# A change to a kernel

A Trainium2 kernel in Tile for eight cores. Each change is traced through the code before it is run; then its result is given, and at the end why.

## The inputs

From the reference program:

~~~python
D_MODEL = 2048
BATCH = 1
SEQ = 256
DEPTH = 1
HEAD_DIM = 128
NSA_HEADS = 8
NSA_KV = 2
NSA_WIDTH = NSA_HEADS * HEAD_DIM
DSA_HEADS = 8
DSA_KV = 2
DSA_WIDTH = DSA_HEADS * HEAD_DIM
CMP_LEN = 32
CMP_STRIDE = 16
CMP_HIDDEN = 256
SEL_BLOCK = 64
SEL_TOPN = 16
WINDOW = 512
IDX_HEADS = 16
IDX_DIM = 64
DSA_TOPK_MAX = 256
PLE_DIM = 256
Q_BLOCK = 128
EPS = 1e-6
NEG = -1e30
FORCE_SCORE = 1e4
IN_SPLITS = (
    NSA_HEADS * HEAD_DIM,
    NSA_KV * HEAD_DIM,
    NSA_KV * HEAD_DIM,
    NSA_KV * HEAD_DIM,
    NSA_KV * HEAD_DIM,
    NSA_KV * HEAD_DIM,
    NSA_KV * HEAD_DIM,
    NSA_HEADS * 3,
    NSA_WIDTH,
    DSA_HEADS * HEAD_DIM,
    DSA_KV * HEAD_DIM,
    DSA_KV * HEAD_DIM,
    IDX_HEADS * IDX_DIM,
    IDX_DIM,
    IDX_HEADS,
    DSA_WIDTH,
    D_MODEL,
    D_MODEL,
)
IN_WIDTH = sum(IN_SPLITS)
kernel_name = "hybrid_nsa_dsa_gated_merge"
_drawn_inputs = setup_float32
def setup_float32(seed: int = 0) -> dict:
    key = jax.random.key(0)
    ks = jax.random.split(key, 24)
    L = DEPTH
    def nrm(k, shape, scale):
        return jax.random.normal(k, shape, jnp.float32) * scale
    def gain(k, shape):
        return 1.0 + 0.01 * jax.random.normal(k, shape, jnp.float32)
    return {
        "x": nrm(ks[0], (BATCH, SEQ, D_MODEL), 1.0),
        "p": nrm(ks[1], (DEPTH, BATCH, SEQ, PLE_DIM), 1.0),
        "norm_g": gain(ks[2], (L, D_MODEL)),
        "w_in": nrm(ks[3], (L, D_MODEL, IN_WIDTH), D_MODEL ** -0.5),
        "nsa_q_g": gain(ks[4], (L, HEAD_DIM)),
        "nsa_kc_g": gain(ks[5], (L, HEAD_DIM)),
        "nsa_ks_g": gain(ks[6], (L, HEAD_DIM)),
        "nsa_kw_g": gain(ks[7], (L, HEAD_DIM)),
        "cmp_pe_k": nrm(ks[8], (L, CMP_LEN, HEAD_DIM), 0.1),
        "cmp_w1_k": nrm(ks[9], (L, CMP_LEN * HEAD_DIM, CMP_HIDDEN), (CMP_LEN * HEAD_DIM) ** -0.5),
        "cmp_w2_k": nrm(ks[10], (L, CMP_HIDDEN, HEAD_DIM), CMP_HIDDEN ** -0.5),
        "cmp_pe_v": nrm(ks[11], (L, CMP_LEN, HEAD_DIM), 0.1),
        "cmp_w1_v": nrm(ks[12], (L, CMP_LEN * HEAD_DIM, CMP_HIDDEN), (CMP_LEN * HEAD_DIM) ** -0.5),
        "cmp_w2_v": nrm(ks[13], (L, CMP_HIDDEN, HEAD_DIM), CMP_HIDDEN ** -0.5),
        "dsa_q_g": gain(ks[14], (L, HEAD_DIM)),
        "dsa_k_g": gain(ks[15], (L, HEAD_DIM)),
        "w_up_nsa": nrm(ks[16], (L, NSA_WIDTH, D_MODEL), NSA_WIDTH ** -0.5),
        "w_up_dsa": nrm(ks[17], (L, DSA_WIDTH, D_MODEL), DSA_WIDTH ** -0.5),
        "w_out": nrm(ks[18], (L, D_MODEL, D_MODEL), D_MODEL ** -0.5),
        "ple_norm_g": gain(ks[19], (L, D_MODEL)),
        "w_ple_gate": nrm(ks[20], (L, D_MODEL, D_MODEL), D_MODEL ** -0.5),
        "w_ple_proj": nrm(ks[21], (L, PLE_DIM, D_MODEL), PLE_DIM ** -0.5),
    }
def setup_float32(seed=0):
    import zlib
    import numpy as np
    out = dict(_drawn_inputs(seed))
    spreads = {}
    factors = {'norm_g': 3.732,
     'nsa_q_g': 8.0,
     'nsa_kc_g': 36.139,
     'nsa_ks_g': 8.0,
     'nsa_kw_g': 8.0,
     'cmp_pe_k': 8.0,
     'cmp_w1_k': 2.778,
     'cmp_w2_k': 2.702,
     'cmp_pe_v': 6.647,
     'dsa_q_g': 8.0,
     'dsa_k_g': 8.0,
     'ple_norm_g': 64.0}
    for name, (base, spread) in spreads.items():
        noise = np.random.default_rng([zlib.crc32(name.encode()), seed]).standard_normal(out[name].shape)
        drawn = base * np.exp(spread * noise) if base else spread * noise
        out[name] = __import__('jax').numpy.asarray(drawn.astype(out[name].dtype))
    for name, factor in factors.items():
        out[name] = (out[name] * factor).astype(out[name].dtype)
    return out
def setup_inputs():
    return {k: jnp.asarray(v).astype(jnp.bfloat16) for k, v in setup_float32(0).items()}
~~~

## The kernel

This version passes the check below. Parts that the changes do not touch are left out, as marked.

~~~python
import numpy as np
import ml_dtypes
import concourse.bass as bass
from concourse import mybir
F32 = mybir.dt.float32
BF = mybir.dt.bfloat16
FR = mybir.dt.float32r
ACT = mybir.ActivationFunctionType
ALU = mybir.AluOpType
AX = mybir.AxisListType
EIGHT = ("core_a", "core_b", "hbm")
QUAD = ("core_a", "hbm")
GROUPS = [list(range(8))]
EPS = 1e-6
NEG = -1e30
def input_shard_spec():
    return {
        "w_up_nsa": (None, None, EIGHT),
        "w_up_dsa": (None, None, EIGHT),
        "w_out": (None, None, EIGHT),
        "w_ple_gate": (None, None, EIGHT),
        "w_ple_proj": (None, None, EIGHT),
# ... lines 23 to 28 left out
OFF = {}
# ... lines 30 to 73 left out
def kernel(tc, ins, outs):
# ... lines 75 to 77 left out
    NT = tb.shape[2]
# ... lines 79 to 87 left out
    pid = nc.sync.partition_id()
    x = ins["x"][0]
    w_in = ins["w_in"][0]
    V, A, P = nc.vector, nc.scalar, nc.gpsimd
    SYNC = mybir.DependencyInfo(mybir.DependencyClass.Sync, mybir.DependencyReason.DATA)
    with (
        tc.sbuf_pool(name="sb", bufs=1) as sb,
        tc.sbuf_pool(name="tmp", bufs=2) as tmp,
        tc.psum_pool(name="ps", bufs=2) as psp,
        tc.manual_schedule(),
    ):
        share = {"wOPG": "xr", "wM1": "x_sb", "wZ": "KVS", "zzs": "SCS", "zth": "HDS"}
        def S(name, shape, dt=F32):
            return sb.tile(shape, dt, name=name, tag=share.get(name, name))
        def tp(shape, dt, name):
            return psp.tile(shape, dt, name=name, tag="tp", bufs=2)
        def pj(shape, name, dt=F32):
            return psp.tile(shape, dt, name=name, tag="pj", bufs=3)
        def mgp(shape, name, dt=F32):
            return psp.tile(shape, dt, name=name, tag="mg", bufs=1)
        def scp(shape, name, dt=F32):
            return psp.tile(shape, dt, name=name, tag="sc", bufs=2)
        held = [None]
        def load(dst, src, eng=None):
            i = (eng or nc.sync).dma_start(out=dst, in_=src)
            if eng is None and held[0] is not None:
                tc.add_manual_dep(i.ins, held[0].ins.name, SYNC, reason="behind a send")
            return i
        def cast(eng, dst, src):
            if eng is A:
                eng.copy(dst, src)
            else:
                eng.tensor_copy(dst, src)
        warm = S("warm", [128, 1])
        V.memset(warm[:], 0.0)
        A.activation(warm[:], warm[:], ACT.Exp)
        ones_b = S("ones_b", [128, 1], BF)
        V.memset(ones_b[:], 1.0)
        onesf = S("onesf", [128, 128])
        V.memset(onesf[:], 1.0)
        nhalf = S("nhalf", [128, 4])
        V.memset(nhalf[:], -0.5)
        scr = S("scr", [1, 8])
        wz = S("wz", [128, 256], BF)
        P.memset(wz[:], 0.0)
        def warmup(n):
            wp = tp([128, 256], F32, "wp")
            for _ in range(n):
                nc.tensor.matmul(wp[:], lhsT=wz[:, 0:128], rhs=wz[:], start=True, stop=True)
        warmup(14)
        x_sb = S("x_sb", [128, 2, 2048], BF)
        idb = S("idb", [128, 128], BF)
        idf = S("idf", [128, 128])
        vec = S("vec", [16, 128], BF)
        vec2 = S("vec2", [24, 128], BF)
        T = S("T", [128, NT])
        cmk = S("cmk", [32, 256])
        bia = S("bia", [128, 544], BF)
        xs = S("xs", [128, 2, 256], BF)
        pl = S("pl", [128, 2, 256], BF)
        def tcol(k):
            lo, hi = OFF[k]
            return T[:, lo:hi]
# ... lines 151 to 153 left out
        A.dma_start(out=idb[:], in_=d_idb[:, :])
        A.dma_start(out=vec[0:16, :], in_=ins["norm_g"][0].rearrange("(k p) -> k p", p=128))
        A.copy(idf[:], idb[:])
        for j, nm in enumerate(["nsa_q_g", "nsa_kc_g", "nsa_ks_g", "nsa_kw_g", "dsa_q_g", "dsa_k_g"]):
            load(vec2[j:1 + j, :], ins[nm][:, :], P)
        load(vec2[6:8, :], ins["ple_norm_g"][0].rearrange("(k p) -> k p", p=128), A)
        load(vec2[8:16, :], ins["cmp_pe_k"][0], A)
        load(vec2[16:24, :], ins["cmp_pe_v"][0], A)
        pix = S("pix", [24, 384], BF)
        def wsrc(off, n, k0, k1):
            return w_in[k0 * 128:k1 * 128, bass.ds(off, n)].rearrange("(k p) c -> p k c", p=128)
        def stage(off, n, k0, k1):
            t = sb.tile([128, k1 - k0, n], BF, name="st", tag="st", bufs=6)
            load(t[:], wsrc(off, n, k0, k1))
            return t
        def wload(t, nm, parts=1):
            src = ins[nm][0].rearrange("(k p) c -> p k c", p=128)
            st = src.shape[1] // parts
            for i in range(parts):
                load(t[:, i * st:(i + 1) * st, :], src[:, i * st:(i + 1) * st, :])
            return t
        wM = [S("wM1", [128, 16, 256], BF), S("wM2", [128, 16, 256], BF)]
        def mload(j, i):
            load(wM[j][:, 8 * i:8 * i + 8, :], wsrc((7272, 9320)[j] + pid * 256, 256, 8 * i, 8 * i + 8))
        wIK = S("wIK", [128, 16, 80], BF)
        iqs = []
        for i in range(2):
            load(wIK[:, 8 * i:8 * i + 8, :], wsrc(6168, 80, 8 * i, 8 * i + 8))
            for k in (8 * i, 8 * i + 4):
                iqs.append(stage(5144 + pid * 128, 128, k, k + 4))
        load(T[:], d_tb[bass.ds(pid, 1), :, :].rearrange("o p c -> (o p) c"))
        kvoff = 1024 + pid * 256 + (pid // 6) * 2072
# ... lines 186 to 191 left out
        load(cmk[:], d_cm[bass.ds(pid, 1), :, :].rearrange("o p c -> (o p) c"))
        wPP = S("wPP", [128, 2, 256], BF)
        w1 = [S("w1k", [128, 8, 256], BF), S("w1v", [128, 8, 256], BF)]
        def w1load(j):
            load(w1[j][:], ins["cmp_w1_" + "kv"[j]][0].rearrange("(l p) h -> p l h", p=128))
        KVS = S("KVS", [128, 8, 2, 128], FR)
        KVR = S("KVR", [128, 8, 2, 128], FR)
        SCS = S("SCS", [128, 2, 256], FR)
        SCR = S("SCR", [128, 2, 256], FR)
        MBS = S("MBS", [32, 256], BF)
        MB = S("MB", [128, 2, 256], BF)
        HDS = S("HDS", [128, 8, 64])
        HDR = S("HDR", [128, 8, 64])
        OS = [S("OS0", [128, 256], BF), S("OS1", [128, 256], BF)]
        OG = [S("OG0", [128, 8, 256], BF), S("OG1", [128, 8, 256], BF)]
        YS = [S("YS0", [128, 256], BF), S("YS1", [128, 256], BF)]
        YG = [S("YG0", [128, 8, 256], BF), S("YG1", [128, 8, 256], BF)]
        HS = [S("HS0", [128, 256], BF), S("HS1", [128, 256], BF)]
        HG = OG
        QS = S("QS", [1, 256], FR)
        QG = S("QG", [8, 256], FR)
        FS = [S("FS0", [128, 256], BF), S("FS1", [128, 256], BF)]
        FG = YG
        couts = [KVR, SCR, MB, HDR, *OG, *YG, QG]
        with tc.collective(replica_groups=GROUPS, shared_outs=[t[:] for t in couts], sems=len(couts) + 4) as cc:
            semq = list(cc.sems)
            ngate = [0]
            def send(dst, src, gate=False, **kw):
                sem = semq.pop()
                inc = cc.remote_dma_broadcast_einops(dst[:], src, remote_sem=sem, **kw)
                if gate:
                    n = ngate[0]
                    ngate[0] += 1
                    held[0] = P.memset(scr[:, n:n + 1], 0.0)
                cc.wait_inc(sem, inc, acquire=[dst[:]])
            idb2 = S("idb2", [128, 128], BF)
            P.tensor_scalar(idb2[:], idb[:], 2.0, None, ALU.mult)
            idbh = S("idbh", [128, 128], BF)
            P.tensor_scalar(idbh[:], idb[:], 0.5, None, ALU.mult)
            G = S("G", [128, 40])
            gq = S("gq", [128, 4])
            vp = tp([128, 16], BF, "vp")
            nc.tensor.transpose(vp[:], vec[:], idb[0:16, 0:16])
            V.tensor_copy(G[:, 0:16], vp[:])
            def ring(name, dt=FR):
                return sb.tile([128, 16 if dt == BF else 8, 264], dt, name=name, tag="wr", bufs=3)
            xr = S("xr", [128, 16, 256], FR)
            xh = S("xh", [128, 16, 256], BF)
            for k4 in range(4):
                xp = pj([128, 4, 256], "xp", BF)
                for j in range(4):
                    k = k4 * 4 + j
                    for a in range(2):
                        nc.tensor.transpose(xp[:, j, a * 128:(a + 1) * 128], x_sb[:, a, k * 128:(k + 1) * 128], idb[:])
                for j in range(4):
                    k = k4 * 4 + j
                    if k4 % 2 == 0:
                        A.activation(xr[:, k, :], xp[:, j, :], ACT.Copy, scale=G[:, k:k + 1])
                    else:
                        V.tensor_scalar(xr[:, k, :], xp[:, j, :], G[:, k:k + 1], None, ALU.mult)
                    if k in (12, 13):
                        cast(V, WA[0][:, 4 * k - 48:4 * k - 44, 0:128], iqs[k - 12][:])
                    if k == 7:
                        WA = [ring("WA"), ring("WA")]
# ... lines 256 to 259 left out
            def square(eng, i, a):
                xc = x_sb[:, a, i * 1024:(i + 1) * 1024]
                if eng is A:
                    junk = tmp.tile([128, 1024], BF, name="junk", bufs=1)
                    A.activation(junk[:], xc, ACT.Square, accum_out=ssq4[:, a, i:i + 1])
                else:
                    junkv = KVS[:, 0:2, :, :].rearrange("p s a d -> p (s a d)").bitcast(BF)
                    V.scalar_tensor_tensor(junkv, xc, 1.0, xc, ALU.mult, ALU.mult, accum_out=ssq4[:, a, i:i + 1])
            P.memset(SCS[:, 0, 128:256].bitcast(F32), 0.0)
            onesr = S("onesr", [128, 128], FR)
            P.tensor_copy(onesr[:], onesf[:])
            vp2 = tp([128, 24], BF, "vp2")
            nc.tensor.transpose(vp2[:], vec2[:], idb[0:24, 0:24])
            cast(P, WA[1][:, :, 128:208], wIK[:, 8:16, :])
# ... lines 274 to 280 left out
            ms = S("ms", [128, 2])
            V.tensor_tensor(ms[:], ssq4[:, :, 0], ssq4[:, :, 1], ALU.add)
            V.tensor_scalar(ms[:], ms[:], 1.0 / 2048, EPS, ALU.mult, ALU.add)
            rstd = S("rstd", [128, 2])
            P.tensor_tensor(rstd[:], ms[:], nhalf[:, 0:2], ALU.pow)
            WK = [ring("WK"), ring("WK")]
            cast(V, WK[0][:, 0:4, 0:256], kvs[0][:])
            idn = S("idn", [128, 2, 128], FR)
            A.activation(idn[:, 0, :], idf[:], ACT.Copy, scale=tcol("nsa"))
            A.activation(idn[:, 1, :], idf[:], ACT.Copy, scale=tcol("dsa"))
            idd = S("idd", [128, 128], BF)
            A.activation(idd[:], idb[:], ACT.Copy, scale=tcol("dsa"))
            def nat(ps, W, k0, k1, n=256, major=False):
                ka = [(k, a) for k in range(k0, k1) for a in range(2)]
                for k, a in sorted(ka, key=lambda v: v[1]) if major else ka:
                    nc.tensor.matmul(ps[a][:], lhsT=xr[:, k, a * 128:(a + 1) * 128], rhs=W[k // 8][:, k % 8, 0:n],
                                     start=(k == 0), stop=(k == 15))
            def both(pool, name):
                ps = pool([128, 2, 256], name)
                return ps
            def trn(ps, W, k0, k1, cs=(0, 1), zero=True):
                for c in cs:
                    for k in range(k0, k1):
                        nc.tensor.matmul(ps[:, c, :], lhsT=W[:, k, c * 128:(c + 1) * 128], rhs=xh[:, k, :], start=(k == 0 and (c == 0 or not zero)), stop=(k == 15 and (c == 1 or not zero)))
            warmup(10)
            pas = [pj([128, 256], "pA") for a in range(2)]
            nat(pas, WA, 0, 4)
            nat(pas, WA, 4, 8)
            nat(pas, WA, 8, 12)
            nat(pas, WA, 12, 16, major=True)
            cast(P, WK[0][:, 4:8, 0:256], kvs[1][:])
            cast(P, WK[1][:, 0:4, 0:256], kvs[2][:])
            TR = S("TR", [128, 384], FR)
# ... lines 314 to 319 left out
            ikd = [pas[a][:, 128:192].unsqueeze(1).to_broadcast([128, 2, 64]) for a in range(2)]
            A.copy(iqn[:, 0, :], pas[0][:, 0:128])
            V.tensor_scalar(ikn[:, 0, :, :], ikd[0], rstd[:, 0:1], None, ALU.mult)
            A.copy(iqn[:, 1, :], pas[1][:, 0:128])
            V.tensor_scalar(ikn[:, 1, :, :], ikd[1], rstd[:, 1:2], None, ALU.mult)
            kvp = [pj([128, 256], "pB"), mgp([128, 256], "pB")]
            nat(kvp, WK, 0, 1)
            iqT = S("iqT", [128, 256], FR)
# ... lines 328 to 333 left out
            def headw(a):
                for j in range(2):
                    t2 = tmp.tile([128, 16], F32, name="t2")
                    lo = OFF["iwh"][0] + 16 * j
                    V.scalar_tensor_tensor(t2[:], pas[a][:, 192:208], 1.0, T[:, lo:lo + 16], ALU.mult, ALU.mult, accum_out=iwn[:, a, j:j + 1])
# ... lines 339 to 343 left out
            WQ = [ring("WQ"), ring("WQ")]
# ... lines 345 to 351 left out
            for a in range(2):
                nk = 128 * (a + 1)
                t4 = tmp.tile([128, 256], F32, name="t4")
                A.activation(t4[:, 0:nk], isc[a][1][:, 0:nk], ACT.Relu)
                t3 = tmp.tile([128, 256], F32, name="t3")
# ... lines 357 to 383 left out
            for a in range(2):
                for g in range(2):
                    junk2 = tmp.tile([128, 128], BF, name="junk2")
# ... lines 387 to 393 left out
            def topk(n):
                for _ in range(n):
                    m8 = tmp.tile([32, 8], F32, name="m8")
                    V.max(m8[:], wk[:])
                    V.match_replace(wk[:], m8[:], wk[:], -3e38)
# ... lines 399 to 432 left out
            for a in range(2):
                for j in range(2):
                    junk2 = tmp.tile([128, 128], BF, name="junk2")
# ... lines 436 to 460 left out
            class Soft:
                def __init__(self, b, j):
                    self.j, self.kTt, self.gate = j, kT[b], gv[:, :, j, 1 + b]
                def scores(self, extra=None):
                    self.sp = scp([128, 512], "ssc")
                    for a in range(2):
                        dst = self.sp[:, a * 256:a * 256 + 256]
                        nk = 128 * (a + 1)
                        nc.tensor.matmul(dst, lhsT=idh[self.j][:], rhs=bia[:, a * 256:a * 256 + 256], start=True, stop=False)
                        nc.tensor.matmul(dst, lhsT=qT[:, self.j, a * 128:(a + 1) * 128], rhs=self.kTt[:], start=False, stop=extra is None)
                        if extra is not None:
                            nc.tensor.matmul(dst[:, 0:nk], lhsT=idd[:], rhs=extra[:, a, 0:nk], start=False, stop=True)
                def top(self):
                    self.nm = tmp.tile([128, 2], F32, name="nmx")
                    for a in range(2):
                        V.tensor_reduce(self.nm[:, a:a + 1], self.sp[:, a * 256:a * 256 + 128 * (a + 1)], AX.X, ALU.max, negate=True)
                def exp(self):
                    self.pr = tmp.tile([128, 384], BF, name="pr")
                    self.sm = tmp.tile([128, 2], F32, name="sm")
                    for a in (1, 0):
                        lo, nk = (0, 128) if a == 0 else (128, 256)
                        A.activation(self.pr[:, lo:lo + nk], self.sp[:, a * 256:a * 256 + nk], ACT.Exp, bias=self.nm[:, a:a + 1], accum_out=self.sm[:, a:a + 1])
                def norm(self):
                    rc = tmp.tile([128, 2], F32, name="rc")
                    V.reciprocal(rc[:], self.sm[:])
                    V.tensor_tensor(rc[:], rc[:], self.gate, ALU.mult)
                    p2 = tmp.tile([128, 384], BF, name="p2")
                    for a in range(2):
                        lo, nk = (0, 128) if a == 0 else (128, 256)
                        V.tensor_scalar(p2[:, lo:lo + nk], self.pr[:, lo:lo + nk], rc[:, a:a + 1], None, ALU.mult)
                    self.p2 = p2
                def turn_(self):
                    self.ptp = tp([128, 384], BF, "ptp")
                    for i in range(3):
                        nc.tensor.transpose(self.ptp[:, i * 128:(i + 1) * 128], self.p2[:, i * 128:(i + 1) * 128], idb[:])
                def copy_(self):
                    self.pT = tmp.tile([128, 384], BF, name="pT")
                    A.copy(self.pT[:], self.ptp[:])
                def turn(self):
                    self.turn_()
                    self.copy_()
                def pv(self, o, v, first):
                    nc.tensor.matmul(o[:], lhsT=v[:, 0, :], rhs=self.pT[:, 0:256], start=first, stop=False)
                    nc.tensor.matmul(o[:, 128:256], lhsT=v[:, 1, :], rhs=self.pT[:, 256:384], start=False, stop=False)
# ... lines 505 to 508 left out
            def zout(j, o):
                oz = tmp.tile([128, 256], F32, name="oz")
                V.tensor_tensor(oz[:], o[:], zzs[:, j, :], ALU.mult)
                V.scalar_tensor_tensor(OS[j][:], zth[:, j, :], 1.0, oz[:], ALU.add, ALU.mult)
            for j in range(2):
                qtp = tp([128, 256], F32, "qtp")
                for a in range(2):
                    nc.tensor.transpose(qtp[:, a * 128:(a + 1) * 128], qn[:, a, j, :], idf[:])
                A.copy(qT[:, j, :], qtp[:])
            cp = pj([128, 2, 256], "cp")
            cin = S("cin", [128, 2, 8, 16], BF)
            def window(j):
                nc.tensor.matmul(cp[:, j, :], lhsT=vec2[:], rhs=pix[:, j * 128:j * 128 + 256], start=True, stop=False)
                for b in range(2):
                    nc.tensor.matmul(cp[:, j, :], lhsT=KVR[:, j, b, :], rhs=TR[:, b * 128:b * 128 + 256], start=False, stop=(b == 1))
            topk(2)
            V.tensor_scalar(MBS[:], wk[:], -2e38, NEG, ALU.is_gt, ALU.mult)
            send(MB, MBS[:], repeat="R (a p) k -> S (R p) a k", sizes={"a": 2}, gate=True)
            load(wZ[:, 0:8, :], wsrc(zoff, 256, 0, 8))
            kp1 = pj([128, 256], "kp1")
            for a in range(2):
                nc.tensor.transpose(kp1[:, a * 128:(a + 1) * 128], KVR[:, 4, a, :].bitcast(F32), idf[:])
            A.activation(kT[1][:], kp1[:], ACT.Copy, scale=gq[:, 1:2])
            window(0)
            window(1)
            A.copy(cin[:].rearrange("p j l n -> p j (l n)"), cp[:, :, 0:128])
            w0.scores()
            w0.top()
            w0.exp()
            hp = pj([128, 4, 16], "hp")
            for j in range(2):
                for i in range(2):
                    for l in range(8):
                        nc.tensor.matmul(hp[:, 2 * j + i, :], lhsT=w1[j][:, l, i * 128:(i + 1) * 128], rhs=cin[:, j, l, :], start=(l == 0), stop=(l == 7))
            kp0 = tp([128, 256], F32, "kp0")
            for a in range(2):
                for i in range(2):
                    nc.tensor.matmul(kp0[:, a * 128:(a + 1) * 128], lhsT=KVR[:, 2 + 4 * i, a, :], rhs=idn[:, i, :], start=(i == 0), stop=(i == 1))
            A.activation(kT[0][:], kp0[:], ACT.Copy, scale=gq[:, 0:1])
            w1_.scores()
            P.tensor_copy(vv[1][:], KVR[:, 5, :, :])
            v0f = S("v0f", [128, 2, 128])
            P.tensor_scalar(v0f[:], KVR[:, 3, :, :], tcol("nsa"), None, ALU.mult)
            w2f = S("w2f", [128, 2, 256], FR)
            for j in range(2):
                P.tensor_copy(w2f[:, :, j * 128:(j + 1) * 128], w2[j][:])
            lo = OFF["grp"][0]
            V.tensor_tensor(HDS[:], hp[:].rearrange("p i n -> p (i n)").unsqueeze(1).to_broadcast([128, 8, 64]),
                            T[:, lo:lo + 8].unsqueeze(2).to_broadcast([128, 8, 64]), ALU.mult)
            send(HDR, HDS[:], rearrange="R p S f -> S p R f", gate=True)
            load(wZ[:, 8:16, :], wsrc(zoff, 256, 8, 16))
            mload(1, 1)
            mload(0, 0)
            mload(0, 1)
            wUU = ring("wUU", BF)
            wU = [wUU[:, 0:8, 0:256], wUU[:, 8:16, 0:256]]
            wload(wU[1], "w_up_dsa")
            wload(wU[0], "w_up_nsa")
            load(xs[:], x[:, bass.ds(pid * 256, 256)].rearrange("(a p) c -> p a c", p=128))
            wOPG = S("wOPG", [128, 32, 256], BF)
            wO = wOPG[:, 0:16, :]
            wos = ins["w_out"][0].rearrange("(k p) c -> p k c", p=128)
            v0g = S("v0g", [128, 2, 128])
            P.tensor_scalar(v0g[:], KVR[:, 7, :, :], tcol("dsa"), None, ALU.mult)
            P.tensor_tensor(vv[0][:], v0f[:], v0g[:], ALU.add)
            cast(P, xh[:, 12:16, :], xr[:, 12:16, :])
            w0.norm()
            w1_.top()
            f0.scores(MB)
            w0.turn()
            w1_.exp()
            f0.top()
            zp = both(pj, "zp")
            trn(zp, wZ, 0, 8, (0,))
            hs = S("hs", [128, 64])
            V.tensor_reduce(hs[:], HDR[:].rearrange("p r f -> p f r"), AX.X, ALU.add)
            o = [pj([128, 256], "o") for j in range(2)]
            w0.pv(o[0], vv[1], True)
            f1.scores(MB)
            hth = S("hth", [128, 64])
            A.activation(hth[:], hs[:], ACT.Tanh, scale=0.5)
            w1_.norm()
            ht = S("ht", [128, 4, 16], FR)
            V.scalar_tensor_tensor(ht[:].rearrange("p i n -> p (i n)"), hth[:], 1.0, hs[:], ALU.add, ALU.mult)
            f0.exp()
            trn(zp, wZ, 0, 2, (1,))
            w1_.turn()
            f1.top()
            kcp = tp([16, 2, 256], F32, "kcp")
            for j in range(2):
                for i in range(2):
                    nc.tensor.matmul(kcp[:, j, :], lhsT=ht[:, j * 2 + i, :], rhs=w2f[:, i, :], start=(i == 0), stop=(i == 1))
            kcs = S("kcs", [16, 2])
            jk3 = S("jk3", [16, 128])
            A.activation(jk3[:], kcp[:, 0, 0:128], ACT.Square, accum_out=kcs[:, 0:1])
            P.tensor_scalar(kcs[:, 0:1], kcs[:, 0:1], 1.0 / 512, EPS, ALU.mult, ALU.add)
            P.tensor_tensor(kcs[:, 1:2], kcs[:, 0:1], nhalf[0:16, 0:1], ALU.pow)
            w1_.pv(o[1], vv[1], True)
            f1.exp()
            f0.norm()
            vc = S("vc", [16, 128], BF)
            V.tensor_scalar(vc[:], kcp[:, 1, 128:256], 0.5, None, ALU.mult)
            trn(zp, wZ, 2, 8, (1,))
            f0.turn()
            trn(zp, wZ, 8, 11, (0,))
            kcn = S("kcn", [16, 128])
            V.tensor_scalar(kcn[:], kcp[:, 0, 0:128], kcs[:, 1:2], 0.5, ALU.mult, ALU.mult)
            kctp = tp([128, 16], F32, "kctp")
            nc.tensor.transpose(kctp[:], kcn[:], idf[0:16, 0:16])
            kcT = S("kcT", [128, 16], FR)
            V.tensor_scalar(kcT[:], kctp[:], gq[:, 2:3], None, ALU.mult)
            f1.norm()
            f0.pv(o[0], vv[0], False)
            csp = scp([128, 2, 2, 16], "csp")
            for j in range(2):
                for a in range(2):
                    nc.tensor.matmul(csp[:, j, a, :], lhsT=idh[j][:], rhs=bia[:, 512 + a * 16:528 + a * 16], start=True, stop=False)
                    nc.tensor.matmul(csp[:, j, a, :], lhsT=qT[:, j, a * 128:(a + 1) * 128], rhs=kcT[:], start=False, stop=True)
            trn(zp, wZ, 11, 16, (0,))
            f1.turn()
            trn(zp, wZ, 8, 16, (1,))
            f1.pv(o[1], vv[0], False)
            cpr = S("cpr", [128, 2, 2, 16])
            cnm = S("cnm", [128, 2, 2])
            csm = S("csm", [128, 2, 2])
            V.tensor_reduce(cnm[:], csp[:], AX.X, ALU.max, negate=True)
            V.tensor_tensor(cpr[:], csp[:], cnm[:].unsqueeze(3).to_broadcast([128, 2, 2, 16]), ALU.add)
            A.activation(cpr[:], cpr[:], ACT.Exp)
            V.tensor_reduce(csm[:], cpr[:], AX.X, ALU.add)
            V.reciprocal(csm[:], csm[:])
            V.tensor_tensor(csm[:], csm[:], gv[:, :, :, 0].rearrange("p a j -> p j a"), ALU.mult)
            cp2 = S("cp2", [128, 2, 2, 16], BF)
            V.tensor_tensor(cp2[:], cpr[:], csm[:].unsqueeze(3).to_broadcast([128, 2, 2, 16]), ALU.mult)
            cptp = tp([16, 512], BF, "cptp")
            for j in range(2):
                for a in range(2):
                    nc.tensor.transpose(cptp[:, j * 256 + a * 128:j * 256 + (a + 1) * 128], cp2[:, j, a, :], idb[:])
            cpT = S("cpT", [16, 512], BF)
            A.copy(cpT[:], cptp[:])
            trn(mps, wM[1], 8, 14, (0,))
            for j in range(2):
                nc.tensor.matmul(o[j][:], lhsT=vc[:], rhs=cpT[:, j * 256:(j + 1) * 256], start=False, stop=True)
                V.tensor_tensor(zzs[:, j, :], zp[:, j, :], rb[:], ALU.mult)
                A.activation(zth[:, j, :], zzs[:, j, :], ACT.Tanh, scale=0.5)
            for j in range(2):
                zout(j, o[j])
                send(OG[j], OS[j][:], gate=(j == 1), repeat="R p t -> S p R t")
            load(pl[:], ins["p"][0, 0].rearrange("(a p) c -> p a c", p=128))
            wload(wPP[:], "w_ple_proj")
            load(wO[:, 0:8, :], wos[:, 0:8, :])
            load(wO[:, 8:16, :], wos[:, 8:16, :])
            mp0 = [scp([128, 256], "mp0") for c in range(2)]
            def mgate(i, m, c):
                zz = tmp.tile([128, 256], F32, name="zz")
                V.tensor_tensor(zz[:], m, rb[:], ALU.mult)
                A.activation(sig[:, i, c, :], zz[:], ACT.Tanh, scale=0.5)
            trn(mps, wM[1], 14, 16, (0,))
            trn(mps, wM[1], 8, 16, (1,))
            for c in range(2):
                mgate(1, mps[:, c, :], c)
            for c in range(2):
                for k in range(16):
                    nc.tensor.matmul(mp0[c][:], lhsT=wM[0][:, k, c * 128:(c + 1) * 128], rhs=xh[:, k, :], start=(k == 0), stop=(k == 15))
                mgate(0, mp0[c][:], c)
            ups = [[(mgp if (i, c) == (0, 1) else pj)([128, 256], "up") for c in range(2)] for i in range(2)]
            def upmm(i, c, j):
                for r in range(4):
                    nc.tensor.matmul(ups[i][c][:], lhsT=wU[i][:, 2 * r + j, c * 128:(c + 1) * 128], rhs=OG[j][:, 4 * i + r, :], start=(j == 0 and r == 0), stop=(j == 1 and r == 3))
            plT = S("plT", [128, 2, 256], BF)
            plp = tp([128, 2, 256], BF, "plp")
            for kt in range(2):
                for a in range(2):
                    nc.tensor.transpose(plp[:, kt, a * 128:(a + 1) * 128], pl[:, a, kt * 128:(kt + 1) * 128], idb[:])
            A.copy(plT[:], plp[:])
            m1 = S("m1", [128, 2, 256])
            for c in range(2):
                for j in range(2):
                    for i in (1, 0):
                        upmm(i, c, j)
                V.scalar_tensor_tensor(m1[:, c, :], sig[:, 1, c, :], 1.0, ups[1][c][:], ALU.add, ALU.mult)
                t8 = tmp.tile([128, 256], F32, name="t8")
                V.scalar_tensor_tensor(t8[:], sig[:, 0, c, :], 1.0, ups[0][c][:], ALU.add, ALU.mult)
                V.tensor_tensor(YS[c][:], t8[:], m1[:, c, :], ALU.add)
                send(YG[c], YS[c][:], gate=(c == 1), repeat="R p t -> S p R t")
            wPG = wload(wOPG[:, 16:32, :], "w_ple_gate", 2)
            def pleproj():
                for a in range(2):
                    pp = tp([128, 256], F32, "pp")
                    for kt in range(2):
                        nc.tensor.matmul(pp[:], lhsT=plT[:, kt, a * 128:(a + 1) * 128], rhs=wPP[:, kt, :], start=(kt == 0), stop=(kt == 1))
                    A.activation(ple[:, a, :], pp[:], ACT.Copy, scale=0.5)
            ple = S("ple", [128, 2, 256])
            xo = [pj([128, 256], "xo") for c in range(2)]
            for c in range(2):
                for a in range(2):
                    nc.tensor.matmul(xo[c][:, a * 128:(a + 1) * 128], lhsT=xs[:, a, c * 128:(c + 1) * 128], rhs=idb2[:], start=(a == 0), stop=False)
            x2T = S("x2T", [128, 2, 256])
            sqp = scp([1, 256], "sqp")
            for y in range(2):
                if y == 1:
                    pleproj()
                for c in range(2):
                    for R in range(8):
                        nc.tensor.matmul(xo[c][:], lhsT=wO[:, R * 2 + y, c * 128:(c + 1) * 128], rhs=YG[y][:, R, :], start=False, stop=(y == 1 and R == 7))
            for c in range(2):
                V.tensor_scalar(HS[c][:], xo[c][:], G[:, 22 + c:23 + c], None, ALU.mult)
                send(HG[c], HS[c][:], repeat="R p t -> S p R t")
                sq = tmp.tile([128, 256], BF, name="sq")
                A.activation(sq[:], xo[c][:], ACT.Square)
                nc.tensor.matmul(sqp[:], lhsT=ones_b[:], rhs=sq[:], start=(c == 0), stop=(c == 1))
                A.copy(x2T[:, c, :], xo[c][:])
            V.tensor_copy(QS[:], sqp[:])
            send(QG, QS[:], repeat="R p f -> S (R p) f")
            xa = S("xa", [128, 2, 256])
            for a in range(2):
                xnp = tp([128, 256], F32, "xnp")
                for c in range(2):
                    nc.tensor.transpose(xnp[:, c * 128:(c + 1) * 128], x2T[:, c, a * 128:(a + 1) * 128], idf[:])
                V.scalar_tensor_tensor(xa[:, a, :], xnp[:], 0.5, ple[:, a, :], ALU.mult, ALU.add)
            zo = [pj([128, 256], "zo") for a in range(2)]
            def zmm(y, a, r0, r1):
                for R in range(r0, r1):
                    nc.tensor.matmul(zo[a][:], lhsT=HG[y][:, R, a * 128:(a + 1) * 128], rhs=wPG[:, R * 2 + y, :], start=(y == 0 and R == 0), stop=(y == 1 and R == 7))
            zmm(0, 0, 0, 8)
            zmm(0, 1, 0, 8)
            rp = tp([128, 2, 2], F32, "rp")
            for a in range(2):
                nc.tensor.matmul(rp[:, a, :], lhsT=QG[:, a * 128:(a + 1) * 128], rhs=onesr[0:8, 0:2], start=True, stop=True)
            v2 = S("v2", [128, 2])
            V.tensor_scalar(v2[:], rp[:, :, 0], 1.0 / 8192, EPS, ALU.mult, ALU.add)
            r2 = S("r2", [128, 2])
            P.tensor_tensor(r2[:], v2[:], nhalf[:, 0:2], ALU.pow)
            V.tensor_scalar(r2[:], r2[:], 0.25, None, ALU.mult)
            zmm(1, 0, 0, 8)
            zmm(1, 1, 0, 8)
            for a in range(2):
                th = tmp.tile([128, 256], F32, name="th")
                A.activation(th[:], zo[a][:], ACT.Tanh, scale=r2[:, a:a + 1])
                t9 = tmp.tile([128, 256], F32, name="t9")
                V.tensor_tensor(t9[:], th[:], ple[:, a, :], ALU.mult)
                V.tensor_tensor(FS[a][:], t9[:], xa[:, a, :], ALU.add)
                send(FG[a], FS[a][:], repeat="R p f -> S p R f")
                nc.sync.dma_start(out=out[0, a * 128:(a + 1) * 128, :], in_=FG[a][:].rearrange("p r f -> p (r f)"))
~~~

## The check

Each version is built for the chip and then run in the instruction-level simulator with its race detector on. The run must end, and the outputs must be finite and agree with the reference within bounds. A version can fail by a data race, a semaphore race, a deadlock, NaN or inf, wrong values, a read of memory that it has not written, or a refusal by the build. The simulator fills memory that was never written with NaN and refuses most reads of bytes that still belong to an earlier tile. Tile gives a tile its slot at its first write; tiles of one tag take their slots in the order in which the code first writes them, while other ready work may be reordered; a deadlock over slots is found when the kernel is built.

## Change 1, to the kernel above

~~~diff
--- before.py
+++ after.py
@@ -166,8 +166,8 @@
             t = sb.tile([128, k1 - k0, n], BF, name="st", tag="st", bufs=6)
             load(t[:], wsrc(off, n, k0, k1))
             return t
-        def wload(t, nm, parts=1):
-            src = ins[nm][0].rearrange("(k p) c -> p k c", p=128)
+        def wload(t, nm, parts=1, k0=0, k1=None):
+            src = ins[nm][0].rearrange("(k p) c -> p k c", p=128)[:, k0:k1, :]
             st = src.shape[1] // parts
             for i in range(parts):
                 load(t[:, i * st:(i + 1) * st, :], src[:, i * st:(i + 1) * st, :])
@@ -207,12 +207,12 @@
         YS = [S("YS0", [128, 256], BF), S("YS1", [128, 256], BF)]
         YG = [S("YG0", [128, 8, 256], BF), S("YG1", [128, 8, 256], BF)]
         HS = [S("HS0", [128, 256], BF), S("HS1", [128, 256], BF)]
-        HG = OG
-        QS = S("QS", [1, 256], FR)
-        QG = S("QG", [8, 256], FR)
+        HG = [KVR[:, 0:4, :, :].rearrange("p s a d -> p (s a d)").bitcast(BF).rearrange("p (r t) -> p r t", r=8), OG[1]]
+        QS = [S("QS0", [1, 128], FR), S("QS1", [1, 128], FR)]
+        QG = [S("QG0", [8, 128], FR), S("QG1", [8, 128], FR)]
         FS = [S("FS0", [128, 256], BF), S("FS1", [128, 256], BF)]
         FG = YG
-        couts = [KVR, SCR, MB, HDR, *OG, *YG, QG]
+        couts = [KVR, SCR, MB, HDR, *OG, *YG, *QG]
         with tc.collective(replica_groups=GROUPS, shared_outs=[t[:] for t in couts], sems=len(couts) + 4) as cc:
             semq = list(cc.sems)
             ngate = [0]
@@ -624,21 +624,22 @@
                 for a in range(2):
                     nc.tensor.matmul(csp[:, j, a, :], lhsT=idh[j][:], rhs=bia[:, 512 + a * 16:528 + a * 16], start=True, stop=False)
                     nc.tensor.matmul(csp[:, j, a, :], lhsT=qT[:, j, a * 128:(a + 1) * 128], rhs=kcT[:], start=False, stop=True)
+            f1.turn_()
             trn(zp, wZ, 11, 16, (0,))
-            f1.turn()
             trn(zp, wZ, 8, 16, (1,))
-            f1.pv(o[1], vv[0], False)
             cpr = S("cpr", [128, 2, 2, 16])
             cnm = S("cnm", [128, 2, 2])
             csm = S("csm", [128, 2, 2])
             V.tensor_reduce(cnm[:], csp[:], AX.X, ALU.max, negate=True)
             V.tensor_tensor(cpr[:], csp[:], cnm[:].unsqueeze(3).to_broadcast([128, 2, 2, 16]), ALU.add)
+            f1.copy_()
             A.activation(cpr[:], cpr[:], ACT.Exp)
             V.tensor_reduce(csm[:], cpr[:], AX.X, ALU.add)
             V.reciprocal(csm[:], csm[:])
             V.tensor_tensor(csm[:], csm[:], gv[:, :, :, 0].rearrange("p a j -> p j a"), ALU.mult)
             cp2 = S("cp2", [128, 2, 2, 16], BF)
             V.tensor_tensor(cp2[:], cpr[:], csm[:].unsqueeze(3).to_broadcast([128, 2, 2, 16]), ALU.mult)
+            f1.pv(o[1], vv[0], False)
             cptp = tp([16, 512], BF, "cptp")
             for j in range(2):
                 for a in range(2):
@@ -657,6 +658,8 @@
             wload(wPP[:], "w_ple_proj")
             load(wO[:, 0:8, :], wos[:, 0:8, :])
             load(wO[:, 8:16, :], wos[:, 8:16, :])
+            wPG = wOPG[:, 16:32, :]
+            wload(wOPG[:, 16:24, :], "w_ple_gate", 1, 0, 8)
             mp0 = [scp([128, 256], "mp0") for c in range(2)]
             def mgate(i, m, c):
                 zz = tmp.tile([128, 256], F32, name="zz")
@@ -670,78 +673,75 @@
                 for k in range(16):
                     nc.tensor.matmul(mp0[c][:], lhsT=wM[0][:, k, c * 128:(c + 1) * 128], rhs=xh[:, k, :], start=(k == 0), stop=(k == 15))
                 mgate(0, mp0[c][:], c)
-            ups = [[(mgp if (i, c) == (0, 1) else pj)([128, 256], "up") for c in range(2)] for i in range(2)]
-            def upmm(i, c, j):
-                for r in range(4):
-                    nc.tensor.matmul(ups[i][c][:], lhsT=wU[i][:, 2 * r + j, c * 128:(c + 1) * 128], rhs=OG[j][:, 4 * i + r, :], start=(j == 0 and r == 0), stop=(j == 1 and r == 3))
+            ups = [[(mgp if (a, i) == (1, 0) else pj)([128, 2, 128], "up") for i in (1, 0)][::-1] for a in range(2)]
             plT = S("plT", [128, 2, 256], BF)
             plp = tp([128, 2, 256], BF, "plp")
             for kt in range(2):
                 for a in range(2):
                     nc.tensor.transpose(plp[:, kt, a * 128:(a + 1) * 128], pl[:, a, kt * 128:(kt + 1) * 128], idb[:])
             A.copy(plT[:], plp[:])
-            m1 = S("m1", [128, 2, 256])
-            for c in range(2):
-                for j in range(2):
-                    for i in (1, 0):
-                        upmm(i, c, j)
-                V.scalar_tensor_tensor(m1[:, c, :], sig[:, 1, c, :], 1.0, ups[1][c][:], ALU.add, ALU.mult)
-                t8 = tmp.tile([128, 256], F32, name="t8")
-                V.scalar_tensor_tensor(t8[:], sig[:, 0, c, :], 1.0, ups[0][c][:], ALU.add, ALU.mult)
-                V.tensor_tensor(YS[c][:], t8[:], m1[:, c, :], ALU.add)
-                send(YG[c], YS[c][:], gate=(c == 1), repeat="R p t -> S p R t")
-            wPG = wload(wOPG[:, 16:32, :], "w_ple_gate", 2)
-            def pleproj():
-                for a in range(2):
-                    pp = tp([128, 256], F32, "pp")
-                    for kt in range(2):
-                        nc.tensor.matmul(pp[:], lhsT=plT[:, kt, a * 128:(a + 1) * 128], rhs=wPP[:, kt, :], start=(kt == 0), stop=(kt == 1))
-                    A.activation(ple[:, a, :], pp[:], ACT.Copy, scale=0.5)
+            m1 = S("m1", [128, 2, 2, 128])
+            for a in range(2):
+                ta = slice(a * 128, (a + 1) * 128)
+                for i in (1, 0):
+                    for c in range(2):
+                        for j in range(2):
+                            for r in range(4):
+                                nc.tensor.matmul(ups[a][i][:, c, :], lhsT=wU[i][:, 2 * r + j, c * 128:(c + 1) * 128], rhs=OG[j][:, 4 * i + r, ta],
+                                                 start=(j == 0 and r == 0), stop=(j == 1 and r == 3))
+                V.scalar_tensor_tensor(m1[:, a, :, :], sig[:, 1, :, ta], 1.0, ups[a][1][:], ALU.add, ALU.mult)
+                t8 = tmp.tile([128, 2, 128], F32, name="t8")
+                V.scalar_tensor_tensor(t8[:], sig[:, 0, :, ta], 1.0, ups[a][0][:], ALU.add, ALU.mult)
+                V.tensor_tensor(YS[a][:].rearrange("p (c t) -> p c t", c=2), t8[:], m1[:, a, :, :], ALU.add)
+                send(YG[a], YS[a][:], gate=(a == 1), repeat="R p t -> S p R t")
+            wload(wOPG[:, 24:32, :], "w_ple_gate", 1, 8, 16)
             ple = S("ple", [128, 2, 256])
-            xo = [pj([128, 256], "xo") for c in range(2)]
-            for c in range(2):
-                for a in range(2):
-                    nc.tensor.matmul(xo[c][:, a * 128:(a + 1) * 128], lhsT=xs[:, a, c * 128:(c + 1) * 128], rhs=idb2[:], start=(a == 0), stop=False)
-            x2T = S("x2T", [128, 2, 256])
-            sqp = scp([1, 256], "sqp")
-            for y in range(2):
-                if y == 1:
-                    pleproj()
+            for a in range(2):
+                pp = tp([128, 256], F32, "pp")
+                for kt in range(2):
+                    nc.tensor.matmul(pp[:], lhsT=plT[:, kt, a * 128:(a + 1) * 128], rhs=wPP[:, kt, :], start=(kt == 0), stop=(kt == 1))
+                A.activation(ple[:, a, :], pp[:], ACT.Copy, scale=0.5)
+            x2T = S("x2T", [128, 2, 2, 128])
+            xa = S("xa", [128, 2, 256])
+            xo = [pj([128, 2, 128], "xo") for a in range(2)]
+            def xomm(a, c):
+                yg = YG[a][:].rearrange("p r (c t) -> p r c t", c=2)
+                nc.tensor.matmul(xo[a][:, c, :], lhsT=xs[:, a, c * 128:(c + 1) * 128], rhs=idb2[:], start=True, stop=False)
+                for k in range(16):
+                    nc.tensor.matmul(xo[a][:, c, :], lhsT=wO[:, k, c * 128:(c + 1) * 128], rhs=yg[:, k // 2, k % 2, :], start=False, stop=(k == 15))
+            sqs = []
+            def xopost(a):
                 for c in range(2):
-                    for R in range(8):
-                        nc.tensor.matmul(xo[c][:], lhsT=wO[:, R * 2 + y, c * 128:(c + 1) * 128], rhs=YG[y][:, R, :], start=False, stop=(y == 1 and R == 7))
-            for c in range(2):
-                V.tensor_scalar(HS[c][:], xo[c][:], G[:, 22 + c:23 + c], None, ALU.mult)
-                send(HG[c], HS[c][:], repeat="R p t -> S p R t")
+                    V.tensor_scalar(HS[a][:, c * 128:(c + 1) * 128], xo[a][:, c, :], G[:, 22 + c:23 + c], None, ALU.mult)
+                send(HG[a], HS[a][:], repeat="R p t -> S p R t")
                 sq = tmp.tile([128, 256], BF, name="sq")
-                A.activation(sq[:], xo[c][:], ACT.Square)
-                nc.tensor.matmul(sqp[:], lhsT=ones_b[:], rhs=sq[:], start=(c == 0), stop=(c == 1))
-                A.copy(x2T[:, c, :], xo[c][:])
-            V.tensor_copy(QS[:], sqp[:])
-            send(QG, QS[:], repeat="R p f -> S (R p) f")
-            xa = S("xa", [128, 2, 256])
-            for a in range(2):
+                A.activation(sq[:], xo[a][:].rearrange("p c t -> p (c t)"), ACT.Square)
+                A.copy(x2T[:, a, :, :], xo[a][:])
+                sqs.append(sq)
+            def sums(a):
+                sqp = scp([1, 128], "sqp")
+                for c in range(2):
+                    nc.tensor.matmul(sqp[:], lhsT=ones_b[:], rhs=sqs[a][:, c * 128:(c + 1) * 128], start=(c == 0), stop=(c == 1))
+                V.tensor_copy(QS[a][:], sqp[:])
+                send(QG[a], QS[a][:], repeat="R p f -> S (R p) f")
+            def natural(a):
                 xnp = tp([128, 256], F32, "xnp")
                 for c in range(2):
-                    nc.tensor.transpose(xnp[:, c * 128:(c + 1) * 128], x2T[:, c, a * 128:(a + 1) * 128], idf[:])
+                    nc.tensor.transpose(xnp[:, c * 128:(c + 1) * 128], x2T[:, a, c, :], idf[:])
                 V.scalar_tensor_tensor(xa[:, a, :], xnp[:], 0.5, ple[:, a, :], ALU.mult, ALU.add)
+            v2 = S("v2", [128, 2])
+            r2 = S("r2", [128, 2])
             zo = [pj([128, 256], "zo") for a in range(2)]
-            def zmm(y, a, r0, r1):
-                for R in range(r0, r1):
-                    nc.tensor.matmul(zo[a][:], lhsT=HG[y][:, R, a * 128:(a + 1) * 128], rhs=wPG[:, R * 2 + y, :], start=(y == 0 and R == 0), stop=(y == 1 and R == 7))
-            zmm(0, 0, 0, 8)
-            zmm(0, 1, 0, 8)
-            rp = tp([128, 2, 2], F32, "rp")
-            for a in range(2):
-                nc.tensor.matmul(rp[:, a, :], lhsT=QG[:, a * 128:(a + 1) * 128], rhs=onesr[0:8, 0:2], start=True, stop=True)
-            v2 = S("v2", [128, 2])
-            V.tensor_scalar(v2[:], rp[:, :, 0], 1.0 / 8192, EPS, ALU.mult, ALU.add)
-            r2 = S("r2", [128, 2])
-            P.tensor_tensor(r2[:], v2[:], nhalf[:, 0:2], ALU.pow)
-            V.tensor_scalar(r2[:], r2[:], 0.25, None, ALU.mult)
-            zmm(1, 0, 0, 8)
-            zmm(1, 1, 0, 8)
-            for a in range(2):
+            def zmm(a, k0, k1):
+                hg = HG[a][:].rearrange("p r (c t) -> p r c t", c=2)
+                for k in range(k0, k1):
+                    nc.tensor.matmul(zo[a][:], lhsT=hg[:, k // 2, k % 2, :], rhs=wPG[:, k, :], start=(k == 0), stop=(k == 15))
+            def rstd2(a):
+                rp = tp([128, 2], F32, "rp")
+                nc.tensor.matmul(rp[:], lhsT=QG[a][:], rhs=onesr[0:8, 0:2], start=True, stop=True)
+                V.tensor_scalar(v2[:, a:a + 1], rp[:, 0:1], 16.0 / 8192, 16.0 * EPS, ALU.mult, ALU.add)
+                P.tensor_tensor(r2[:, a:a + 1], v2[:, a:a + 1], nhalf[:, 0:1], ALU.pow)
+            def last(a):
                 th = tmp.tile([128, 256], F32, name="th")
                 A.activation(th[:], zo[a][:], ACT.Tanh, scale=r2[:, a:a + 1])
                 t9 = tmp.tile([128, 256], F32, name="t9")
@@ -749,3 +749,21 @@
                 V.tensor_tensor(FS[a][:], t9[:], xa[:, a, :], ALU.add)
                 send(FG[a], FS[a][:], repeat="R p f -> S p R f")
                 nc.sync.dma_start(out=out[0, a * 128:(a + 1) * 128, :], in_=FG[a][:].rearrange("p r f -> p (r f)"))
+            xomm(0, 0)
+            xomm(0, 1)
+            xopost(0)
+            xomm(1, 0)
+            sums(0)
+            xomm(1, 1)
+            xopost(1)
+            natural(0)
+            zmm(0, 0, 4)
+            rstd2(0)
+            sums(1)
+            zmm(0, 4, 16)
+            natural(1)
+            last(0)
+            zmm(1, 0, 4)
+            rstd2(1)
+            zmm(1, 4, 16)
+            last(1)
~~~

### Trace

1. The hunks, in order.
 - `wload` gains `k0`, `k1` and slices its DRAM source.
 - `HG[0]` becomes a bf16 view of `KVR[:, 0:4]`. `HG[1]` stays `OG[1]`. `QS` and `QG` split into two [1,128] and two [8,128] tiles, and `couts` grows to 10.
 - `f1.turn()` splits into `turn_` before the `zp` matmuls and `copy_` before the `cpr` Exp. `f1.pv` moves behind `cp2`.
 - Half of `w_ple_gate` is loaded earlier, into `wOPG[:, 16:24]`.
 - The tail from `ups` to `last` is split by token half `a` instead of feature half `c`. It touches `YS/YG/HS/HG/QS/QG`, `xo`, `zo`, `sqp`, `xnp`, `rp`, and tags pj, mg, sc, tp.
 - A new issue order ends the code.

2. `wload`. The default `[:, 0:None, :]` keeps the whole chunk axis, so `w_up_dsa` still has 8 chunks in one part. `wload(..., 1, 0, 8)` gives `st` = 8 into an 8-chunk destination, and (1, 8, 16) fills 24:32. Both halves of `wPG` are written before `zmm` reads them. `wOPG` shares a tag with `xr` (16 KiB each). Its first write is still `load(wO[:, 0:8, :])`, so the slot order is unaltered.

3. Semaphores. `sems=len(couts) + 4` was 9 + 4 = 13 and is now 10 + 4 = 14. Sends: KVR, SCR, MB, HDR (the first two in omitted lines), OG×2, YG×2, HG×2, QG×2, FG×2 = 14. The old tally with one QG was 13, which agrees. Each `semq.pop()` yields its own semaphore, so no increment of one send can satisfy another's wait. The number of gates is also unchanged, so the columns of `scr` are as before.

4. Shape of `HG[0]`. `KVR[:, 0:4]` holds 4·2·128 = 1024 four-byte elements, or 4096 bytes. As bf16 that is 2048 = 8·256, matching `r=8`. The source `HS[a]` is bf16 [128,256], and `repeat="R p t -> S p R t"` fills 8 rows of 256. The kernel already builds a bitcast view after a rearrange for `junkv`. `HG[a][:]` and `dst[:]` slice an AP, which is ordinary. `KVR` itself is in `couts`.

5. Can a peer write `HG[0]` while this core still reads `KVR` slots 0 to 3? Printed readers: `window(0)` and `window(1)` read slots 0 and 1, `kp0` reads slot 2 (and 6), `v0f` reads slot 3. Slots 4 to 7 lie outside the view. A peer sends `HG[0]` after `xomm(0, c)`, which reads `yg[:, k // 2, ...]` for k = 0..15, hence all eight cores' `YS[0]`. This core's `YS[0]` needs all eight `OS`, its own included. Its `OS` needs `o`, which follows from `cin` (slots 0, 1), `kT[0]` (slot 2) and `vv[0]` (slot 3 through `v0f`). Every such read is therefore complete before this core's `YG[0]` send, and the semaphore chain carries that to the peer.

6. Would keeping `OG[0]` have been required? No: a peer that has `YG[0]` may send `HG[0]` while this core still runs `ups` for a = 1 from `OG[0]`, so the move to `KVR` is what separates them. For `HG[1] = OG[1]`, the sender needs `xomm(1, c)`, so it needs this core's `YG[1]`. That is sent after `ups[1]`, whose matmuls are the last readers of `OG[1]`.

7. `FG = YG`. A peer's `FG[0]` follows its `zo[0]`, which reads all of `HG[0]`. This core's share follows both `xomm(0, 0)` and `xomm(0, 1)`, the only readers of `YG[0]`. `FG[1]` follows `HG[1]` likewise, after `xomm(1, 1)`. So no tail receive buffer is overwritten under a reader.

8. PSUM order in pj (3 slots). After `zp`, `o[0]`, `o[1]` come `ups[0][1]`, `ups[0][0]`, `ups[1][1]`, with `ups[1][0]` in mg. The list is built in order i = 1, 0 and reversed, so `ups[a][i]` indexes rightly; writes go i = 1 then 0. Then `xo[0]` takes the slot of `ups[0][1]`, `xo[1]` that of `ups[0][0]`, `zo[0]` that of `ups[1][1]`, `zo[1]` that of `xo[0]`. Each previous reader (m1, t8, then the readers of `xo[0]`) precedes on its own queue. mg waits for `mps`, whose reader `mgate(1, ...)` is earlier.

9. tp (2 slots): kctp, f1's ptp, cptp, plp, pp, pp, xnp0, rp0, xnp1, rp1. `xnp0` waits for the first pp, read by ScalarE before `xopost`. `rp0` waits for the second pp, `xnp1` for the `xa` write of half 0, `rp1` for the `v2` write of half 0. sc: `mp0` twice, then `sqp` twice. None of these waits points forward.

10. Accumulation bits. The Trainium skill's PSUM page states that a first matmul clears bits, not data, over the whole bank. In `ups[a][i]`, c = 0 finishes its eight matmuls (j, r from 0,0 to 1,3) before c = 1 starts. `xo[a]` runs 1 + 16 matmuls for c = 0, then 17 for c = 1. `sums(0)` falls between `xomm(1, 0)` and `xomm(1, 1)`, but writes another bank. `o[1]` still gets `f1.pv` with no stop before the `vc` matmul closes it. No open group loses its bits.

11. Cross-core circular wait? TensorE order: xo0, half of xo1, sums0, rest, xnp0, zmm(0, 0..3), rp0, sums1, zmm(0, 4..15), and so on. `zmm(0, 0, 4)` waits for every core's `HS[0]`, which precedes it everywhere. `rp0` waits for `QS[0]`, whose matmul is before it on every core. VectorE writes `QS[1]` after `v2[0]`, which needs `QG[0]` and, since `rp0` is behind `zmm(0, 0, 4)` on TensorE, `HG[0]`. `last(0)` needs `HG[0]` and `r2[0]`; `rstd2(1)` needs `QG[1]`, sent earlier by all. Even with receive waits taken in issue order on one engine, the common order of sends advances.

12. Moved f1 pieces. `p2` is written in `f1.norm()` before `turn_`; `copy_` follows `turn_`; `pv` follows `copy_`. ScalarE copies `ptp` before the Exp, and `cptp` needs the slot of `kctp`, freed by `kcT`. All uses are after writes.

13. Values. `yg[:, k // 2, k % 2, :]` is core R = k//2, feature chunk k%2, the old `R * 2 + y` pairing with `wO`. `zmm` pairs `hg` with `wPG[:, k, :]` the same way. `sig[:, i, :, ta]` is [128,2,128], matching `ups`. `xs` times `idb2` fills each [feature, token] block, now with start=True per c.

14. Norm: (16·s/8192 + 16·EPS)^-0.5 equals 0.25·(s/8192 + EPS)^-0.5, so the dropped multiply is accounted for. `QG[a]` is [8,128] against `onesr[0:8, 0:2]`, giving [128,2]. `sq` is laid out (c t) and summed over c in two matmuls.

15. Operands and space. Each `scalar_tensor_tensor` has one PSUM tensor, within the skill's limit on VectorE. In `rstd2`, GpSimd touches only `v2`, `nhalf`, `r2` in SBUF. `sqs` keeps two `sq` tiles with bufs=2. `QS` and `QG` hold the same total bytes; `m1` and `x2T` keep their sizes.

16. Weighing. No fault was found in order, slots, values or legality. The riskiest access is the remote write into `KVR[:, 0:4]` through a bitcast view, closed by `yg[:, k // 2, k % 2, :]`, which makes each sender wait for every core's `YS[0]`. Residual risk lies in omitted readers of `KVR` and in the builder's treatment of the view. The forecast is a pass.

Verdict before the run: it passes the check (chance of passing: 82 in 100).

### Result

The version passed the check.

## Why change 1 passed

A near version failed with a data race:

~~~text
concourse.bass_interp.WorkerRaceCondition: Worker process crashed during simulation: 1 (exit code 1), 2 (exit code 1), 3 (exit code 1), 4 (exit code 1), 5 (exit code 1), 6 (exit code 1), 7 (exit code 1), 8 (exit code 1)
Worker 1 raised bass_rust.RaceCondition: Multi-core race on OG0_207: prior op issued by core 0, current op issued by core 4 (detected on core 0)
WRITE(OG0_207) without proper synchronization with prior op READ(OG0_207) which is core 0 PE instruction #688, but this WRITE is only synchronized with core 0 PE instructions through #670.
[cut]
~~~

From that version to this one (the hunks that bear on the fault; 3 others are left out):

~~~diff
--- before.py
+++ after.py
@@ -208,5 +208,5 @@
         YG = [S("YG0", [128, 8, 256], BF), S("YG1", [128, 8, 256], BF)]
         HS = [S("HS0", [128, 256], BF), S("HS1", [128, 256], BF)]
-        HG = OG
+        HG = [KVR[:, 0:4, :, :].rearrange("p s a d -> p (s a d)").bitcast(BF).rearrange("p (r t) -> p r t", r=8), OG[1]]
         QS = [S("QS0", [1, 128], FR), S("QS1", [1, 128], FR)]
         QG = [S("QG0", [8, 128], FR), S("QG1", [8, 128], FR)]
~~~

The easiest place to break was the reuse of a receive buffer for `HG[0]`. In the new token split, a peer may send `HG[0]` once `xomm(0, 0)` and `xomm(0, 1)` are done. Those need only every core's `YS[0]`. This core sends `YS[0]` after its a = 0 `ups` matmuls, while its a = 1 matmuls still read `OG[0]` through `rhs=OG[j][:, 4 * i + r, ta]`. The send is a push, and the count that `cc.wait_inc` declares orders the receiver's own later accesses to `dst`; it does not hold a peer's write back from reads still in progress.

The near version kept `HG = OG`, and the message fits: core 4 writes OG0, ordered with core 0's PE only through #670, while core 0 reads OG0 at #688. The message does not name the source line of #688, but in the printed code it can only be an a = 1 `ups` matmul: the a = 0 ones end before the `YS[0]` send, and the `zmm` reads of `HG[0]` come after the write.

The passing line puts `HG[0]` in `KVR[:, 0:4, ...]`. The printed readers of those slots (`window`, `kp0`, `v0f`) finish before this core's `OS`, hence before its `YS[0]`. `HG[1] = OG[1]` stays safe because its send needs every `YS[1]`, produced after the a = 1 matmuls.

The kernel before the change also had `HG = OG`. There every `xo[c]` stopped only at `y == 1`, so no peer sent `HG` before receiving this core's `YS[1]`. The rule comes from the code's dependence chain, and the message shows the race on `OG[0]` where that chain is missing.

On a chip. No chip run of this version is shown, and a pass in the simulator leaves that open.

The trace in hindsight. Steps 5 and 6 decided it. Step 6 names the very race of the near version: a peer holding `YG[0]` may send while this core "still runs `ups` for a = 1 from `OG[0]`". Step 5 shows why `KVR` is free by then. Recounted: 14 sends against 10 + 4 semaphores, 1024 four-byte elements giving 8·256 bf16, 17 matmuls per `xo[a]` half, and the factor 16 under the root giving 0.25. Step 3's KVR and SCR sends, and step 5's list of `KVR` readers, rest partly on left-out lines. The result settles that the builder takes the bitcast view as a send destination and that the run reported no race on it. As to step 11's case of receive waits held on an engine: `cc.wait_inc` as called here executes nothing itself; the later accesses to the buffer in `acquire=` wait for the count.

To carry over. When a send is moved earlier by splitting work differently, check for each reused receive buffer that the data the sender waits for is produced by every receiver after that receiver's last read of the buffer.
